# A change to a kernel

A Trainium2 kernel in raw Bass. Each change is traced through the code before it is run; then its result is given, and at the end why.

## The inputs

From the reference program:

~~~python
D_MODEL = 1024
BATCH = 1
SEQ = 512
DEPTH = 2
D_FF = 2816
MLA_HEADS = 4
MLA_NOPE_DIM = 64
MLA_ROPE_DIM = 32
MLA_V_DIM = 64
MLA_Q_LORA = 256
MLA_KV_LORA = 128
DIFF_HEADS = 4
DIFF_QK_DIM = 32
DIFF_V_DIM = 64
NSA_HEADS = 8
NSA_GROUPS = 2
NSA_DK = 64
NSA_DV = 64
CMP_BLOCK = 32
CMP_STRIDE = 16
CMP_HIDDEN = 256
SEL_BLOCK = 64
SEL_TOPK = 16
WINDOW = 512
NSA_Q_BLOCK = 64
ATTN_Q_BLOCK = 128
ROPE_THETA = 10000.0
EPS = 1e-6
NEG = -1e30
FORCE = 1e4
D_MIX = MLA_HEADS * MLA_V_DIM + DIFF_HEADS * DIFF_V_DIM + NSA_HEADS * NSA_DV
IN_SPLITS = (
    MLA_Q_LORA,
    MLA_KV_LORA,
    MLA_ROPE_DIM,
    DIFF_HEADS * 2 * DIFF_QK_DIM,
    DIFF_HEADS * 2 * DIFF_QK_DIM,
    DIFF_HEADS * DIFF_V_DIM,
    NSA_HEADS * NSA_DK,
    3 * 2 * NSA_GROUPS * NSA_DK,
    NSA_HEADS * 3,
)
N_IN = sum(IN_SPLITS)
DEPTH_2 = 1
GRID_W = 64
CTX_LEN = 256
RET_HEADS = 4
RET_DK = 128
RET_DV = 128
RET_CHUNK = 128
GLA_HEADS = 4
GLA_DK = 64
GLA_DV = 128
GLA_RANK = 16
GLA_TAU = 16.0
def setup_inputs(seed=0):
    out = dict(first_inputs(seed))
    for name, value in second_inputs(seed + 1).items():
        if name != "x":
            out[name + "_2"] = value
    return out
def setup_inputs(seed=0):
    import zlib
    import numpy as np
    out = dict(_drawn_inputs(seed))
    spreads = {}
    factors = {'ffn_norm_g': 3.142,
     'mix_norm_g': 2.919,
     'mla_q_norm_g': 8.0,
     'mla_kv_norm_g': 8.0,
     'diff_norm_g': 5.53,
     'nsa_cmp_pos': 8.0,
     'nsa_cmp_b1': 8.0,
     'nsa_gate_b': 8.0,
     'norm1_w_2': 6.953,
     'norm2_w_2': 2.717,
     'ret_norm_w_2': 8.0,
     'gla_norm_w_2': 7.958,
     'norm3_w_2': 7.591}
    for name, (base, spread) in spreads.items():
        noise = np.random.default_rng([zlib.crc32(name.encode()), seed]).standard_normal(out[name].shape)
        drawn = base * np.exp(spread * noise) if base else spread * noise
        out[name] = jnp.asarray(drawn.astype(out[name].dtype))
    for name, factor in factors.items():
        out[name] = (out[name] * factor).astype(out[name].dtype)
    return out
~~~

## The kernel

This version passes the check below. Parts that the changes do not touch are left out, as marked.

~~~python
from contextlib import ExitStack
import numpy as np
import concourse.bass as bass
from concourse import mybir
F32 = mybir.dt.float32
F32R = mybir.dt.float32r
BF16 = mybir.dt.bfloat16
ALU = mybir.AluOpType
ACT = mybir.ActivationFunctionType
AX_X = mybir.AxisListType.X
P = 128
D = 1024
KD = D // P
T = 512
TT = T // P
# ... lines 16 to 20 left out
EPS = 1e-6
SLOTS = 4
SLOT = KD * P
PARTS = ((0, 8), (8, 8), (16, 6))
FFN_SLOTS = 2 * NF + KD * len(PARTS)
MLA_H, MLA_NOPE, MLA_ROPE = 4, 64, 32
MLA_QK = MLA_NOPE + MLA_ROPE
MLA_QR, MLA_KVR = 256, 128
DIFF_H, DIFF_QK = 4, 32
NSA_H, NSA_G = 8, 2
DV = 64
CMP_BLOCK, CMP_STRIDE, CMP_HID = 32, 16, 256
NC = (T - CMP_BLOCK) // CMP_STRIDE + 1
# ... lines 34 to 48 left out
PROJ_SLOTS = ROW_S0 + N_R
# ... lines 50 to 53 left out
ADA_SLOTS = N_MOD * KD // DEPTH
# ... lines 55 to 63 left out
UNIT_MAPS = ([[("mla", h, 0), ("mla", h + 1, 0)] for h in (0, 2)]
             + [[("diff", h, m), ("diff", h + 1, m)] for h in (0, 2) for m in range(2)]
             + [[(kind, c, 0), (kind, NSA_H // NSA_G + (c ^ 1), 0)] for c in range(NSA_H // NSA_G) for kind in ("slc", "win")])
UN = len(UNIT_MAPS)
NU = UN * TT
# ... lines 69 to 94 stand in the diff
GLA_H, GLA_DK, GLA_RANK, GLA_TAU = 4, 64, 16, 16.0
PAIRS = GLA_H // 2
GRID_W = 64
# ... lines 98 to 100 left out
IN_2.update(rk_ctx=IN_2["rk"], gk_ctx=IN_2["gk"])
# ... lines 102 to 111 left out
for _s, (_kind, _j, _k0, _nk, _n) in enumerate(SLOTS_2):
# ... lines 113 to 143 left out
    def __init__(self, sem, per_layer, start=0):
        self.sem, self.per_layer, self.start = sem, per_layer, start
    def __call__(self, layer, n):
        return self.sem, layer * self.per_layer + (self.start + n)
def build(nc, a, out):
    ctx = ExitStack()
    with ctx:
        top = [(nc.sbuf_base + 63) // 64 * 64]
        def put(name, shape, dt=F32):
            t = nc.alloc_sbuf_tensor_at(name, shape, dt, offset=top[0])
            size = int(np.prod(shape[1:])) * (2 if dt == BF16 else 4)
            top[0] += (size + 31) // 32 * 32
            assert top[0] <= nc.sbuf_usable_end, (name, top[0])
            return t
        def sem(name):
            return ctx.enter_context(nc.semaphore(name))
        def signal(name, per_layer, start=0):
            return Signal(sem(name), per_layer, start)
        x_lat = put("x_lat", [P, KD, T])
        w_raw = put("w_raw", [P, SLOTS, SLOT])
        w_hi = put("w_hi", [P, SLOTS, SLOT], F32R)
        w_lo = put("w_lo", [P, SLOTS, SLOT], F32R)
        h_at = top[0]
        h_hi = put("h_hi", [P, KD, T], F32R)
        h_lo = put("h_lo", [P, KD, T], F32R)
        squares_at = top[0]
        squares = put("squares", [P, 2, TC])
        normed_at = top[0]
        normed = put("normed", [P, 2, TC])
        rstd_at = top[0]
# ... lines 174 to 179 left out
        eps = put("eps", [P, 1])
# ... lines 181 to 222 left out
        q_diff = put("q_diff", [P, 2, T])
# ... lines 224 to 253 left out
        tok_cmp = nc.alloc_sbuf_tensor_at("tok_cmp", [P, 2, T], F32, offset=zone + 4 * 2 * MLA_H * T)
        top[0] = zone + 4 * (2 * MLA_H * T + TT * MLA_H * DV + 2 * 2 * T + TT * 2 * P + 4 * T + 2 * T + 2 * TT * P)
        cmp_p = put("cmp_p", [P, NSA_H, CMP_BLOCK])
        cmp_pt = put("cmp_pt", [P, 2, P])
        probs_t_1 = put("probs_t_1", [P, 2, T])
        assert top[0] <= zone + 4 * (2 * MLA_H * T + TT * MLA_H * DV + 2 * 2 * T + TT * 2 * P + 4 * T + 2 * T + 2 * TT * P + 2 * CMP_BLOCK * CMP_BLOCK // 2 + 2 * T)
# ... lines 260 to 271 stand in the diff
        res = put("res", [P, 3, KD, 2])
        log_decay = put("log_decay", [P, 2, RET_H])
        log_steps = put("log_steps", [P, 4, 2 * RET_H])
# ... lines 275 to 297 left out
        def over(name, shape, at, dt=F32):
# ... lines 299 to 325 left out
        psum = ctx.enter_context(nc.psum_tensor("psum", [P, 8, 512], F32))
# ... lines 327 to 335 left out
        lo_ready = sem("lo_ready")
        slot_used = sem("slot_used")
# ... lines 338 to 350 left out
        LAYER_Y = 2 * len(PARTS) * KD + MIX_Y
        x_updated = signal("x_updated", LAYER_Y, KD)
# ... lines 353 to 379 left out
        hid_ready = signal("hid_ready", 2)
        cmp_kv_done = signal("cmp_kv_done", 1)
# ... lines 382 to 388 stand in the diff
        probs_t_act = signal("probs_t_act", NU)
        probs_t_dve = signal("probs_t_dve", NU)
        o_done = signal("o_done", NU)
        factor_ready = signal("factor_ready", NU)
        probs_ready = signal("probs_ready", NU)
        ada_read = signal("ada_read", ADA_SLOTS)
        ada_turned = signal("ada_turned", ADA_SLOTS // 2)
        cmp_step = signal("cmp_step", 7 * TT + 2)
        cmp_exp = signal("cmp_exp", TT)
# ... lines 398 to 408 stand in the diff
        mod_done = sem("mod_done")
        block2_loaded = sem("block2_loaded")
# ... lines 411 to 476 left out
        def slot_of(layer, s):
            return layer * (LAYER_SLOTS // SLOTS) + s // SLOTS, s % SLOTS
# ... lines 479 to 482 left out
        MIX_S0, MIX_Y0 = FFN_SLOTS, len(PARTS) * KD
        OUT_S0 = MIX_S0 + PROJ_SLOTS
# ... lines 485 to 493 left out
        def key_values(kind, h, m):
            if kind == "mla":
                return (lambda i: q_mla[0:MLA_QK, h, i]), (lambda n: k_mla[0:MLA_QK, h, 0:n]), (lambda b: v_mla[:, b, h * DV:(h + 1) * DV])
            if kind == "diff":
                r, c = 32 * ((2 * h + m) % 4), (2 * h + m) // 4
                return (lambda i: q_diff[r:r + 32, c, i]), (lambda n: k_diff[r:r + 32, c, 0:n]), (lambda b: v_diff[:, b, h * DV:(h + 1) * DV])
            g, c = h // 4, h % 4
            k, v = (k_slc, v_slc) if kind == "slc" else (k_win, v_win)
            r = DV * g
            return (lambda i: q_nsa[r:r + DV, c, i]), (lambda n: k[r:r + DV, 0:n]), (lambda b: v[:, b, r:r + DV])
        def ada_loaded(layer, n):
# ... lines 505 to 524 stand in the diff
            sp.dma_start(ident[:], a["c_ident"]).then_inc(x_rows_loaded, 16)
            sp.dma_start(x_rows[:], a["x"][0].rearrange("(t p) d -> p t d", p=P)).then_inc(x_rows_loaded, 16)
            sp.dma_start(ones[:], a["c_ones"]).then_inc(consts_loaded, 16)
# ... lines 528 to 547 left out
            def load_slot(turn, pos, dst, src):
                sp.wait_ge(lo_ready, turn * SLOTS + (pos + 1))
# ... lines 550 to 689 left out
        def _(pool):
# ... lines 691 to 697 left out
            def attention(layer):
                for u in range(NU):
# ... lines 700 to 702 left out
                    for m, (kind, h, second) in enumerate(UNIT_MAPS[u % UN]):
                        rows, inv = probs[:, u % 3, m, 0:n], scaled_inv[:, 2 * u + m:2 * u + m + 1]
# ... lines 705 to 729 left out
        def _(act):
# ... lines 731 to 743 left out
            def norm_statistics(layer, v, y, groups, done=0, bank=0):
# ... lines 745 to 747 left out
                for g, (x, o, n) in enumerate(groups):
                    last = nc.scalar.activation(rstd[:, o:o + n], psum[:, bank + g, 0:n], ACT.Abs_reciprocal_sqrt,
                                                bias=eps[:, 0:1], scale=-1.0 / D)
                last.then_inc(std_ready.sem, 1)
                act.wait_ge(*std_ready(layer, 2 * v + 1))
                nc.scalar.activation(squares[:, 0, 0:groups[-1][1] + groups[-1][2]], rstd[:, 0:groups[-1][1] + groups[-1][2]], ACT.Square,
                                     scale=(0.5 / D) ** 0.5).then_inc(std_ready.sem, 1)
# ... lines 755 to 817 left out
            def mixer_projections(layer):
# ... lines 819 to 842 left out
                for s in range(N_T):
# ... lines 844 to 853 left out
                    if kind in ROPED or kind == "ng":
                        if ropes >= 2:
                            act.wait_ge(*roped(layer, ropes - 1))
                        scale = DV ** -0.5 if kind == "nq" else DIFF_QK ** -0.5 if kind == "dq" else 1.0
# ... lines 858 to 870 left out
                    if s == 3:
                        act.wait_ge(*latent_sum(layer, 1))
                        nc.scalar.activation(rstd[:, 0:T], psum[:, 2, :], ACT.Sqrt, bias=eps[:, 0:1],
                                             scale=1.0 / MLA_QR).then_inc(latent_std.sem, 1)
                    if s == 4:
                        act.wait_ge(*latent_sum(layer, 2))
                        nc.scalar.activation(squares[:, 0, 0:T], psum[:, 3, :], ACT.Sqrt, bias=eps[:, 0:1],
                                             scale=1.0 / MLA_KVR).then_inc(latent_std.sem, 1)
# ... lines 879 to 885 left out
                for s in range(N_T, ROW_S0):
# ... lines 887 to 890 left out
                    for n in range(n0, n0 + 2) if s < ROW_S0 - 1 else range(n0, LATE_ITEMS):
                        if n in SLOT_ENDS:
                            used(s)
                        else:
                            act.wait_ge(*item_done(layer, n + 1 - sum(e < n for e in SLOT_ENDS)))
# ... lines 896 to 923 left out
            def attention(layer):
                def last_high(i):
                    act.wait_ge(*o_done(layer, (i + 1) * UN))
                    nc.scalar.activation(h_hi[:, 4:8, TILE_AT[i] * P:(TILE_AT[i] + 1) * P], psum[:, 7, :].rearrange("p (c q) -> p c q", c=4),
                                         ACT.Copy).then_inc(o_hi_ready.sem, 1)
                for t in range(NU + X_LAG):
                    i, step = divmod(t, UN)
                    u = t - X_LAG
                    if u >= 0:
                        act.wait_ge(*probs_turned(layer, 2 * u + 1))
                        if u >= 2:
                            act.wait_ge(*o_done(layer, u - 1))
                        n = (TILE_AT[u // UN] + 1) * P
                        nc.scalar.activation(probs_t[u % 2][:, 0, 0:n], psum[:, 4, 0:n], ACT.Copy).then_inc(probs_t_act.sem, 1)
                    if t < NU:
                        act.wait_ge(*max_ready(layer, t + 1))
                        tile = TILE_AT[i]
                        n = (tile + 1) * P
# ... lines 942 to 948 stand in the diff
                        if step == AT_CMP_EXP:
                            act.wait_ge(*cmp_step(layer, 2 + 7 * i + 3))
                            nc.scalar.activation(cmp_p[:, :, 0:NC], cmp_p[:, :, 0:NC], ACT.Exp).then_inc(cmp_exp.sem, 1)
                        if step == AT_LAST and i:
                            last_high(i - 1)
                        if step == AT_FIRST:
# ... lines 955 to 972 stand in the diff
                    split(turn, pos)
                    if c:
                        xg_high(layer, 2, FFN_Y0[1], c - 1, lambda c: layer_gains[:, KD + c:KD + c + 1])
                        square(layer, 2, FFN_Y0[1], c - 1, [(x_lat, 0, T)])
            act.wait_ge(eps_set, 1)
            rows = [(x_lat, 0, T)]
            for c in range(KD - 1):
                square(0, 0, 0, c, rows)
# ... lines 981 to 1011 left out
            for s in range(len(SLOTS_2)):
                outs = [o for o in OUTS_2 if o[0] == s]
                turn, pos = slot_of(LAST, S_MIX2 + s)
                for i, (_, kind, j, t, b) in enumerate(outs):
                    bank = psum[:, b, :]
                    if i == len(outs) - 1 or kind == "gates":
                        act.wait_ge(slot_used, turn * SLOTS + SLOTS + pos + 1)
# ... lines 1019 to 1078 left out
            nc.scalar.activation(chunk_decay[:], psum[:, 2, 0:(TT + TCT) * PAIRS * 4].rearrange("p (n o) -> p n o", o=2), ACT.Exp,
                                 scale=1.0 / GLA_TAU).then_inc(totals_ready, 1)
            copies = 0
            def copy_states(t):
                nonlocal copies
                for way in range(2):
# ... lines 1085 to 1089 left out
                    for r in range(2):
                        rows = slice(GLA_DK * r, GLA_DK * (r + 1))
# ... lines 1092 to 1094 left out
            for t in range(TT + TCT):
# ... lines 1096 to 1098 left out
                nc.scalar.activation(gk_dec[:, t % 2, :, :], psum[:, 4 + t % 2, :].rearrange("p (w n) -> p w n", w=2), ACT.Exp,
                                     scale=1.0 / GLA_TAU).then_inc(suffix_exp, 1)
# ... lines 1101 to 1112 left out
            for n, c, p in units():
# ... lines 1114 to 1116 left out
                nc.scalar.activation(factors[:, n % 2].rearrange("p l n -> p (l n)"), psum[:, 0:4, :].rearrange("p b n -> p (b n)"), ACT.Exp,
                                     scale=1.0 / GLA_TAU).then_inc(factor_exp, 1)
# ... lines 1119 to 1160 left out
        def _(dve):
# ... lines 1162 to 1291 left out
            def mixer_projections(layer):
# ... lines 1293 to 1310 left out
                def block_taps(v):
# ... lines 1312 to 1316 left out
                    def place(g, odd, x):
                        rows = slice(DV * odd, DV * (odd + 1))
# ... lines 1319 to 1340 left out
                nc.vector.tensor_scalar(diff_gain[:], diff_gain[:], lam_layer[:, 1:2], None, ALU.mult).then_inc(lam_step.sem, 1)
                dve.wait_ge(*pos_turned(layer, 1))
                nc.vector.tensor_copy(pos_cols[:], psum[:, 7, 0:2 * CMP_BLOCK]).then_inc(pos_ready.sem, 1)
                root_kv = squares[:, 0, 0:T]
                for n, root in enumerate((rstd[:, 0:T], root_kv)):
                    dve.wait_ge(*latent_std(layer, n + 1))
                    nc.vector.reciprocal(root, root).then_inc(turn_read.sem, 1)
                    events += 1
                dve.wait_ge(*turn_read(layer, 2))
                def latent_low(c):
                    dve.wait_ge(*latent_hi_ready(layer, c + 1))
                    nc.vector.tensor_tensor(latents_lo[:, c, :], normed[:, c % 2, 0:T], latents_hi[:, c, :].bitcast(F32),
                                            ALU.subtract).then_inc(latent_lo_ready.sem, 1)
# ... lines 1354 to 1362 left out
                nc.vector.scalar_tensor_tensor(lam_stats[:, 4:5], lam_stats[:, 3:4], lam_layer[:, 0:1], lam_stats[:, 2:3],
                                               ALU.subtract, ALU.subtract).then_inc(lam_step.sem, 1)
# ... lines 1365 to 1376 left out
                nc.vector.tensor_tensor(gates[:], psum[:, 2 + events % 2, :].rearrange("p (t n) -> p t n", t=TT)[:, :, GATE_AT:P],
                                        gate_bias[:].rearrange("p (o n) -> p o n", o=1).broadcast_to([P, TT, 3 * NSA_H]),
                                        ALU.add).then_inc(turn_read.sem, 1)
# ... lines 1380 to 1384 left out
                nc.vector.tensor_scalar(gates[:], gates[:], 1.0, None, ALU.add).then_inc(gate_step.sem, 1)
                dve.wait_ge(*gate_step(layer, 1))
                nc.vector.reciprocal(gates[:], gates[:]).then_inc(gate_step.sem, 1)
            def cmp_softmax(layer, i):
                n = 2 + 7 * i
# ... lines 1390 to 1400 stand in the diff
                nc.vector.tensor_reduce(cmp_stats[:, 0, :], scores, AX_X, ALU.max).then_inc(cmp_step.sem, 1)
                dve.wait_ge(*cmp_step(layer, n + 2))
                nc.vector.tensor_tensor(scores, scores, wide(cmp_stats[:, 0, :]), ALU.subtract).then_inc(cmp_step.sem, 1)
            def cmp_sums(layer, i):
                n = 2 + 7 * i
                dve.wait_ge(*cmp_exp(layer, i + 1))
                nc.vector.tensor_reduce(cmp_stats[:, 1, :], cmp_p[:, :, 0:NC], AX_X, ALU.add).then_inc(cmp_step.sem, 1)
                dve.wait_ge(*cmp_step(layer, n + 4))
                nc.vector.reciprocal(cmp_stats[:, 1, :], cmp_stats[:, 1, :]).then_inc(cmp_step.sem, 1)
                dve.wait_ge(*cmp_step(layer, n + 5))
                nc.vector.tensor_tensor(cmp_stats[:, 2, :], cmp_stats[:, 1, :],
                                        gates[:, TILE_AT[i], :].rearrange("p (h b) -> p h b", b=3)[:, :, 0], ALU.mult).then_inc(cmp_step.sem, 1)
                dve.wait_ge(*cmp_step(layer, n + 6))
                nc.vector.tensor_scalar(cmp_stats[:, 2, :], cmp_stats[:, 2, :], cmp_any[:, 0:1] if TILE_AT[i] == 0 else 1.0, None,
                                        ALU.mult).then_inc(cmp_step.sem, 1)
            def cmp_turn(layer, i):
                dve.wait_ge(*cmp_turned(layer, i + 1))
                if i:
                    dve.wait_ge(*o_done(layer, (i - 1) * UN + FIRST_NSA + 7))
                nc.vector.tensor_copy(cmp_pt[:], psum[:, 4, 0:2 * P].rearrange("p (g q) -> p g q", g=2)).then_inc(cmp_pt_ready.sem, 1)
# ... lines 1421 to 1427 stand in the diff
                dve.wait_ge(*cmp_step(layer, 1))
                nc.vector.memset(cmp_stats[:], 0.0).then_inc(cmp_step.sem, 1)
                dve.wait_ge(*cmp_step(layer, 2))
# ... lines 1431 to 1438 stand in the diff
                    if 0 <= u < NU:
                        dve.wait_ge(*probs_turned(layer, 2 * u + 2))
                        if u >= 2:
                            dve.wait_ge(*o_done(layer, u - 1))
                        n = (TILE_AT[u // UN] + 1) * P
                        nc.vector.tensor_copy(probs_t[u % 2][:, 1, 0:n], psum[:, 5, 0:n]).then_inc(probs_t_dve.sem, 1)
                    u = t - 1
                    if 0 <= u < NU:
                        dve.wait_ge(*exp_ready(layer, u + 1))
                        cols = slice(2 * u, 2 * u + 2)
                        nc.vector.reciprocal(scaled_inv[:, cols], exp_sum[:, cols]).then_inc(factor_ready.sem, 1)
                    if t - 1 in ADA_AT:
# ... lines 1451 to 1453 left out
                        nc.vector.tensor_tensor(mod[:, :, at], psum[:, ada_bank(n), 2 * P:4 * P].rearrange("p (a g) -> p g a", a=2)[:, 0:2, :], mod[:, :, at],
                                                ALU.add).then_inc(ada_read.sem, 1)
                    if t < NU:
                        at = slice(TILE_AT[i] * P, (TILE_AT[i] + 1) * P)
                        if step == AT_CMP_TURN:
                            cmp_turn(layer, i)
                        if step == AT_CMP:
                            cmp_softmax(layer, i)
                        if step == AT_CMP_EXP:
                            cmp_sums(layer, i)
# ... lines 1464 to 1499 stand in the diff
                        norm_add(layer, 2, c - 1, T)
            for c in range(KD - 1):
# ... lines 1502 to 1527 left out
            def final_norm(v, gain):
                norm_add(LAST, v, KD - 1, T)
                inverse_root(LAST, v, [(0, T)])
                for c in range(KD):
                    nc.vector.scalar_tensor_tensor(x_lat[:, c, :], x_lat[:, c, :], gain(c), rstd[:, 0:T], ALU.mult, ALU.mult).then_inc(x_updated.sem, 1)
# ... lines 1533 to 1563 left out
            steps = 2
# ... lines 1565 to 1708 left out
        def _(pe):
# ... lines 1710 to 1725 left out
            def dense(pos, k0, nk, rhs, outs, before=None):
                for k in range(nk):
                    if before is not None:
                        before(k)
                    for m, (w, r) in enumerate(((w_hi, 0), (w_hi, 1), (w_lo, 0))):
                        for g, dst in enumerate(outs):
                            last = nc.tensor.matmul(dst, w[:, pos, k * P:(k + 1) * P], rhs[g][r](k0 + k),
                                                    start=k == 0 and m == 0, stop=k == nk - 1 and m == 2)
                return last
# ... lines 1735 to 1795 left out
            def mixer_projections(layer):
# ... lines 1797 to 1872 left out
                for n in range(LATE_ITEMS):
# ... lines 1874 to 1897 left out
                    last.then_inc(slot_used if n in SLOT_ENDS else item_done.sem, 1)
# ... lines 1899 to 1919 left out
                for q in range(N_R):
                    weights(ROW_S0 + q)
                    pos = (ROW_S0 + q) % SLOTS
                    for t in range(TT):
# ... lines 1924 to 1927 left out
                        if t == TT - 1:
                            last.then_inc(slot_used, 1)
                        elif q == N_R - 1:
                            last.then_inc(rows_done.sem, 1)
            def attention(layer):
                pe.wait_ge(*copied(layer, ITEMS))
                pe.wait_ge(*roped(layer, EVENTS - 5))
                pe.wait_ge(*turn_read(layer, EVENTS))
                pe.wait_ge(*cmp_kv_ready(layer, 1))
                pe.wait_ge(cond_ready, 2)
# ... lines 1938 to 1949 stand in the diff
                        for m in range(2):
# ... lines 1951 to 1963 stand in the diff
                        for b in range(2):
                            at = (2 + b) * P
                            last = nc.tensor.matmul(psum[:, ada_bank(n), at:at + 2], mod_rows[:, b * P:(b + 1) * P], cond_sum[:], start=True, stop=True)
                        last.then_inc(ada_turned.sem, 1)
                    u = t - X_LAG
                    if 0 <= u < NU:
                        pe.wait_ge(*probs_ready(layer, u + 1))
                        x = TURN_AT["unit", u]
                        for m in range(2):
# ... lines 1973 to 1976 left out
                            for b in range(TILE_AT[u // UN] + 1):
                                last = nc.tensor.transpose(psum[:, 4 + m, b * P:(b + 1) * P], probs[:, u % 3, m, b * P:(b + 1) * P], ident[:])
                            last.then_inc(probs_turned.sem, 1)
                    if t < NU:
                        if step == AT_CMP_TURN:
                            pe.wait_ge(*cmp_scaled(layer, i + 1))
                            pe.wait_ge(*first_turn_read(layer, TURN_AT["cmp", i] - 1))
                            for g in range(NSA_G):
                                last = nc.tensor.transpose(psum[:, 4, g * P:(g + 1) * P],
                                                           cmp_p[:, 4 * g:4 * g + 4, :].rearrange("p h n -> p (h n)"), ident[:])
                            last.then_inc(cmp_turned.sem, 1)
# ... lines 1988 to 2010 stand in the diff
                                nc.tensor.matmul(o_place(kind, h), v_cmp[:, g, c * DV:(c + 1) * DV], cmp_pt[:, g, :], start=True, stop=False)
                        for b in range(TILE_AT[j] + 1):
# ... lines 2013 to 2020 left out
                    if t < NU and step == AT_FIRST + 1:
                        for half in range(2):
                            rows = slice(half * DV, (half + 1) * DV)
                            last = nc.tensor.matmul(psum[rows, 6, 0:2 * P], ones[rows, rows], diff_sq[rows, :], start=True, stop=True)
                        last.then_inc(diff_sum.sem, 1)
                    if t in ADA_AT:
# ... lines 2027 to 2034 stand in the diff
                                last = nc.tensor.matmul(psum[k * COND_M:(k + 1) * COND_M, ada_bank(n), 0:2 * P], cond[:, half * ADA_K + k, :],
# ... lines 2036 to 2049 stand in the diff
                norm_sums(layer, 1, [(0, T)])
                mixer_projections(layer)
                attention(layer)
# ... lines 2053 to 2076 left out
            for s, (kind, j, k0, nk, cols) in enumerate(SLOTS_2):
                turn, pos = slot_of(LAST, S_MIX2 + s)
                pe.wait_ge(lo_ready, turn * SLOTS + (SLOTS + pos + 1))
# ... lines 2080 to 2197 left out
            def gla_scores(n, c, p, half):
# ... lines 2199 to 2203 left out
                for i in range(4):
                    level = 4 * half + i
                    for r in range(2):
                        rows = slice(GLA_DK * r, GLA_DK * (r + 1))
# ... lines 2208 to 2211 left out
            def gla_output(n, c, p):
# ... lines 2213 to 2215 left out
                for r in range(2):
                    rows = slice(GLA_DK * r, GLA_DK * (r + 1))
# ... lines 2218 to 2268 left out
def rope_table(dim):
    inv = np.float32(10000.0) ** (-np.arange(0, dim, 2, dtype=np.float32) / np.float32(dim))
    ang = (np.arange(T, dtype=np.float32)[:, None] * inv[None, :]).astype(np.float32)
    rows = np.arange(P) % (dim // 2)
# ... lines 2273 to 2347 left out
~~~

## The check

Each version is built for the chip and then run in the instruction-level simulator with its race detector on. The run must end, and the outputs must be finite and agree with the reference within bounds. A version can fail by a data race, a semaphore race, a deadlock, NaN or inf, wrong values, a read of memory that it has not written, or a refusal by the build. The simulator fills memory that was never written with NaN and refuses most reads of bytes that still belong to an earlier tile.

## Change 1, to the kernel above

~~~diff
--- before.py
+++ after.py
@@ -69,26 +69,21 @@
 MAPS = 2 * NU
 FIRST_NSA = 2 + DIFF_H
 TILE_AT = (3, 0, 2, 1)
-ADA_STEPS = [UN * i + at for i, steps in enumerate(((0, 2, 5, 7, 9), (1, 5, 8), (1, 3, 5, 7, 9), (1, 3, 5, 7, 9))) for at in steps]
+ADA_STEPS = [UN * i + at for i, steps in enumerate(((0, 2, 4, 6, 8, 13), (3, 6, 9), (3, 5, 7, 9, 13), (3, 5, 7, 9))) for at in steps]
 ADA_AT = {t: n for n, t in enumerate(ADA_STEPS)}
 ADA_K = KD // 2
 ADA_RING = 3
 COND_M = 32
 assert len(ADA_AT) == ADA_SLOTS // 2 and max(ADA_AT) + 1 < NU + 5 and ADA_SLOTS % ADA_RING == 0 and ADA_K * COND_M == P
-AT_CMP, AT_CMP_EXP, AT_CMP_TURN, AT_FIRST, AT_ROOT, AT_DIFF, AT_LAST = 1, 2, 6, 10, 12, 13, 4
+AT_CMP, AT_CMP_EXP, AT_CMP_TURN, AT_FIRST, AT_SUMS, AT_LAST = 1, 2, 6, 10, 12, 4
 X_LAG, O_LAG = 3, 4
-SCORE_ORDER, TURN_ORDER = [], []
+TURN_ORDER = []
 for _t in range(NU + X_LAG):
     _i, _s = divmod(_t, UN)
-    if _t < NU:
-        SCORE_ORDER.append(("unit", _t))
-        if _s == AT_CMP:
-            SCORE_ORDER.append(("cmp", _i))
     if _t >= X_LAG:
         TURN_ORDER.append(("unit", _t - X_LAG))
     if _t < NU and _s == AT_CMP_TURN:
         TURN_ORDER.append(("cmp", _i))
-SCORE_AT = {item: n for n, item in enumerate(SCORE_ORDER)}
 TURN_AT = {item: n for n, item in enumerate(TURN_ORDER)}
 MIX_Y = KD
 RET_H, RET_DK = 4, 128
@@ -260,12 +255,11 @@
         top[0] = latents_at
         probs = put("probs", [P, 3, 2, T])
         probs_t = (put("probs_t_0", [P, 2, T]), probs_t_1)
-        o_diff = put("o_diff", [P, 2 * P])
-        diff_out = put("diff_out", [P, 2 * P])
+        diff_outer = put("diff_outer", [P, 2, 2 * P])
         lam_products = put("lam_products", [P, 2 * DIFF_QK])
         diff_gain = put("diff_gain", [P, 1])
-        mod_rows, diff_sq, diff_root = (nc.alloc_sbuf_tensor_at(name, [P, 2 * P], F32, offset=rstd_at + 4 * 2 * P * i)
-                                        for i, name in enumerate(("mod_rows", "diff_sq", "diff_root")))
+        diff_rows = nc.alloc_sbuf_tensor_at("diff_rows", [P, 3, 2 * P], F32, offset=rstd_at)
+        mod_rows, diff_sq = diff_rows[:, 0, :], diff_rows[:, 1, :]
         top[0] = rope_at
         grid = put("grid", [P, 2, T])
         mod_gain = put("mod_gain", [P, 3, KD, 2])
@@ -382,7 +376,7 @@
         cmp_kv_ready = signal("cmp_kv_ready", 1)
         gate_exp = signal("gate_exp", 1)
         gate_step = signal("gate_step", 2)
-        scores_done = signal("scores_done", NU + TT)
+        scores_done = signal("scores_done", NU + 2 * TT)
         max_ready = signal("max_ready", NU)
         exp_ready = signal("exp_ready", NU)
         probs_turned = signal("probs_turned", 2 * NU)
@@ -398,11 +392,12 @@
         cmp_turned = signal("cmp_turned", TT)
         cmp_pt_ready = signal("cmp_pt_ready", TT)
         cmp_scaled = signal("cmp_scaled", TT)
-        diff_step = signal("diff_step", 3 * TT)
+        diff_step = signal("diff_step", 5)
         diff_sum = signal("diff_sum", TT)
-        diff_std = signal("diff_std", 2 * TT)
-        o_hi_ready = signal("o_hi_ready", 3 * TT)
-        o_lo_ready = signal("o_lo_ready", 3 * TT)
+        diff_squared = signal("diff_squared", TT)
+        diff_moved = signal("diff_moved", TT + 3)
+        o_hi_ready = signal("o_hi_ready", 2 * TT + 2)
+        o_lo_ready = signal("o_lo_ready", 2 * TT + 2)
         log_step = sem("log_step")
         key_step = sem("key_step")
         cond_ready = sem("cond_ready")
@@ -505,20 +500,31 @@
             return aux_loaded[n % ADA_RING](layer, (2 * AUX_V // AUX_RING + n // ADA_RING + 1) * 16)
         def ada_used(layer, n):
             return aux_used(layer, 2 * AUX_V + n)
-        def scores_read(layer, n):
-            kind, of = SCORE_ORDER[n]
-            return exp_ready(layer, of + 1) if kind == "unit" else cmp_step(layer, 2 + 7 * of + 1)
         def first_turn_read(layer, n):
             kind, of = TURN_ORDER[n]
             return probs_t_act(layer, of + 1) if kind == "unit" else cmp_pt_ready(layer, of + 1)
-        def score_banks(item):
-            return 2 * (SCORE_AT[item] % 2)
+        def score_banks(u):
+            return 2 * (u % 2)
+        def unit_scores_done(layer, u):
+            return scores_done(layer, u + 1 + 2 * ((u + UN - 1 - AT_CMP) // UN))
+        def cmp_scores_done(layer, i, g):
+            return scores_done(layer, i * UN + AT_CMP + 1 + 2 * i + g + 1)
+        def diff_sums(tile):
+            return diff_outer[:, tile // 3, :] if tile in (0, 3) else diff_rows[:, 2 * (tile - 1), :]
+        def by_tiles(x, outer):
+            x = x.rearrange("p u n -> p (u n)").rearrange("p (t n) -> p t n", t=TT)
+            return x[:, 0:4:3, :] if outer else x[:, 1:3, :]
+        def sums_by_tiles(outer):
+            return diff_outer[:] if outer else diff_rows[:, 0:3:2, :]
         def o_place(kind, h):
             k = {"mla": 0, "diff": MLA_H, "slc": MLA_H + DIFF_H, "win": MLA_H + DIFF_H}[kind] + h
             half, chunk = k % 2, k // 2
             return psum[half * DV:(half + 1) * DV, 6 + chunk // 4, chunk % 4 * P:(chunk % 4 + 1) * P]
+        def mixed_bank(c):
+            return 0 if c == 1 else 6 + c % 2
         def ada_bank(n):
-            return 6 if ADA_STEPS[n] % UN < AT_LAST else 7
+            pos, step = divmod(ADA_STEPS[n], UN)
+            return 6 if step > AT_SUMS or pos and step < AT_LAST else 7
         block = ctx.enter_context(nc.Block())
         @block.sync
         def _(sp):
@@ -942,7 +948,7 @@
                         for m in range(2):
                             if m and u >= 0:
                                 act.wait_ge(*probs_turned(layer, 2 * u + 2))
-                            last = nc.scalar.activation(probs[:, t % 3, m, 0:n], psum[:, score_banks(("unit", t)) + m, 0:n], ACT.Exp,
+                            last = nc.scalar.activation(probs[:, t % 3, m, 0:n], psum[:, score_banks(t) + m, 0:n], ACT.Exp,
                                                         bias=neg_max[:, 2 * t + m:2 * t + m + 1], accum_out=exp_sum[:, 2 * t + m:2 * t + m + 1])
                         last.then_inc(exp_ready.sem, 1)
                         at = slice(tile * P, (tile + 1) * P)
@@ -955,18 +961,24 @@
                             act.wait_ge(*o_done(layer, i * UN + FIRST_NSA))
                             if i:
                                 act.wait_ge(*diff_sum(layer, i))
-                            nc.scalar.activation(diff_sq[:], psum[:, 6, 2 * P:4 * P], ACT.Square).then_inc(diff_std.sem, 1)
+                            nc.scalar.activation(diff_sq, psum[:, 6, 2 * P:4 * P], ACT.Square).then_inc(diff_squared.sem, 1)
                             nc.scalar.activation(h_hi[:, 0:2, at], psum[:, 6, 0:2 * P].rearrange("p (c q) -> p c q", c=2),
                                                  ACT.Copy).then_inc(o_hi_ready.sem, 1)
-                        if step == AT_ROOT:
+                        if step == AT_SUMS:
                             act.wait_ge(*diff_sum(layer, i + 1))
-                            if i:
-                                act.wait_ge(*diff_step(layer, 3 * i))
-                            nc.scalar.activation(diff_root[:], psum[:, 6, 0:2 * P], ACT.Sqrt, bias=eps[:, 0:1], scale=1.0 / DV).then_inc(diff_std.sem, 1)
-                        if step == AT_DIFF:
-                            act.wait_ge(*diff_step(layer, 3 * i + 3))
-                            nc.scalar.activation(h_hi[:, 2:4, at], diff_out[:].rearrange("p (c q) -> p c q", c=2), ACT.Copy).then_inc(o_hi_ready.sem, 1)
+                            nc.scalar.activation(diff_sums(tile), psum[:, 6, 0:2 * P],
+                                                 ACT.Copy, scale=-1.0).then_inc(diff_moved.sem, 1)
+                act.wait_ge(*diff_moved(layer, TT))
+                act.wait_ge(*probs_turned(layer, 2 * NU - 2))
+                for outer in range(2):
+                    nc.scalar.activation(by_tiles(probs[:, (NU - 3) % 3], outer), sums_by_tiles(outer), ACT.Abs_reciprocal_sqrt, bias=eps[:, 0:1],
+                                         scale=-1.0 / DV).then_inc(diff_moved.sem, 1)
                 last_high(TT - 1)
+                act.wait_ge(*diff_moved(layer, TT + 2))
+                nc.scalar.activation(probs[:, (NU - 2) % 3], probs[:, (NU - 3) % 3], ACT.Square, scale=(0.5 / DV) ** 0.5).then_inc(diff_moved.sem, 1)
+                for c in range(2):
+                    act.wait_ge(*diff_step(layer, 4 + c))
+                    nc.scalar.activation(h_hi[:, 2 + c, :], probs[:, (NU - 1) % 3, c, :], ACT.Copy).then_inc(o_hi_ready.sem, 1)
             def mixer_output(layer):
                 for c in range(KD):
                     turn, pos = slot_of(layer, OUT_S0 + SLOTS + c)
@@ -1390,11 +1402,11 @@
                 scores = cmp_p[:, :, 0:NC]
                 def wide(x):
                     return x.rearrange("p (h o) -> p h o", o=1).broadcast_to([P, NSA_H, NC])
-                dve.wait_ge(*scores_done(layer, SCORE_AT["cmp", i] + 1))
+                dve.wait_ge(*cmp_scores_done(layer, i, 1))
                 if i:
                     dve.wait_ge(*cmp_turned(layer, i))
                 for g in range(NSA_G):
-                    last = nc.vector.tensor_tensor(scores[:, 4 * g:4 * g + 4, :], psum[:, score_banks(("cmp", i)) + g, 0:4 * CMP_BLOCK].rearrange("p (h n) -> p h n", h=4)[:, :, 0:NC],
+                    last = nc.vector.tensor_tensor(scores[:, 4 * g:4 * g + 4, :], psum[:, 6, g * 4 * CMP_BLOCK:(g + 1) * 4 * CMP_BLOCK].rearrange("p (h n) -> p h n", h=4)[:, :, 0:NC],
                                                    cmp_mask[:, TILE_AT[i], :].rearrange("p (o n) -> p o n", o=1).broadcast_to([P, 4, NC]), ALU.add)
                 last.then_inc(cmp_step.sem, 1)
                 dve.wait_ge(*cmp_step(layer, n + 1))
@@ -1421,7 +1433,7 @@
             def attention(layer):
                 def last_low(i):
                     at = slice(TILE_AT[i] * P, (TILE_AT[i] + 1) * P)
-                    dve.wait_ge(*o_hi_ready(layer, 3 * i + 3))
+                    dve.wait_ge(*o_hi_ready(layer, 2 * i + 2))
                     nc.vector.tensor_tensor(h_lo[:, 4:8, at], psum[:, 7, :].rearrange("p (c q) -> p c q", c=4),
                                             h_hi[:, 4:8, at].bitcast(F32), ALU.subtract).then_inc(o_lo_ready.sem, 1)
                 nc.vector.memset(cmp_p[:], 0.0).then_inc(cmp_step.sem, 1)
@@ -1431,8 +1443,8 @@
                 for t in range(NU + O_LAG + 1):
                     i, step = divmod(t, UN)
                     if t < NU:
-                        b = score_banks(("unit", t))
-                        dve.wait_ge(*scores_done(layer, SCORE_AT["unit", t] + 1))
+                        b = score_banks(t)
+                        dve.wait_ge(*unit_scores_done(layer, t))
                         nc.vector.tensor_reduce(neg_max[:, 2 * t:2 * t + 2], psum[:, b:b + 2, 0:(TILE_AT[i] + 1) * P], AX_X, ALU.max,
                                                 negate=True).then_inc(max_ready.sem, 1)
                     u = t - X_LAG
@@ -1464,36 +1476,37 @@
                         if step == AT_LAST and i:
                             last_low(i - 1)
                         if step == AT_FIRST:
-                            dve.wait_ge(*o_hi_ready(layer, 3 * i + 1))
-                            if i:
-                                dve.wait_ge(*diff_step(layer, 3 * i))
-                            nc.vector.tensor_copy(o_diff[:], psum[:, 6, 2 * P:4 * P]).then_inc(diff_step.sem, 1)
+                            dve.wait_ge(*o_hi_ready(layer, 2 * i + 1))
+                            nc.vector.tensor_copy(q_diff[:, :, at], psum[:, 6, 2 * P:4 * P].rearrange("p (c q) -> p c q", c=2))
                             nc.vector.tensor_tensor(h_lo[:, 0:2, at], psum[:, 6, 0:2 * P].rearrange("p (c q) -> p c q", c=2),
                                                     h_hi[:, 0:2, at].bitcast(F32), ALU.subtract).then_inc(o_lo_ready.sem, 1)
-                        if step == AT_ROOT:
-                            dve.wait_ge(*diff_std(layer, 2 * i + 2))
-                            nc.vector.reciprocal(diff_root[:], diff_root[:]).then_inc(diff_step.sem, 1)
-                            dve.wait_ge(*diff_step(layer, 3 * i + 2))
-                            if i:
-                                dve.wait_ge(*o_hi_ready(layer, 3 * i - 1))
-                                dve.wait_ge(*o_lo_ready(layer, 3 * i - 1))
-                            nc.vector.scalar_tensor_tensor(diff_out[:], o_diff[:], diff_gain[:, 0:1], diff_root[:], ALU.mult, ALU.mult).then_inc(diff_step.sem, 1)
-                        if step == AT_DIFF:
-                            dve.wait_ge(*o_hi_ready(layer, 3 * i + 2))
-                            nc.vector.tensor_tensor(h_lo[:, 2:4, at], diff_out[:].rearrange("p (c q) -> p c q", c=2),
-                                                    h_hi[:, 2:4, at].bitcast(F32), ALU.subtract).then_inc(o_lo_ready.sem, 1)
                     if t in ADA_AT:
                         n = ADA_AT[t]
                         dve.wait_ge(*ada_used(layer, 2 * n + 2))
                         if n:
                             dve.wait_ge(*ada_turned(layer, n))
-                        nc.vector.tensor_copy(mod_rows[:], psum[:, ada_bank(n), 0:2 * P]).then_inc(ada_read.sem, 1)
+                        nc.vector.tensor_copy(mod_rows, psum[:, ada_bank(n), 0:2 * P]).then_inc(ada_read.sem, 1)
                 last_low(TT - 1)
+                root, half_square, out = (probs[:, (NU - n) % 3] for n in (3, 2, 1))
+                dve.wait_ge(*diff_moved(layer, TT + 3))
+                for outer in range(2):
+                    nc.vector.scalar_tensor_tensor(by_tiles(half_square, outer), sums_by_tiles(outer), -DV * EPS, by_tiles(half_square, outer),
+                                                   ALU.add, ALU.mult).then_inc(diff_step.sem, 1)
+                dve.wait_ge(*diff_step(layer, 2))
+                nc.vector.scalar_tensor_tensor(root, half_square, 1.5, root, ALU.add, ALU.mult).then_inc(diff_step.sem, 1)
+                dve.wait_ge(*diff_step(layer, 3))
+                dve.wait_ge(*o_lo_ready(layer, 2 * TT - 1))
+                for c in range(2):
+                    nc.vector.scalar_tensor_tensor(out[:, c, :].rearrange("p (t q) -> p t q", t=TT), q_diff[:, c, :].rearrange("p (t q) -> p t q", t=TT), diff_gain[:, 0:1],
+                                                   root.rearrange("p u n -> p (u n)").rearrange("p (t c q) -> p c t q", t=TT, c=2)[:, c], ALU.mult, ALU.mult).then_inc(diff_step.sem, 1)
+                for c in range(2):
+                    dve.wait_ge(*o_hi_ready(layer, 2 * TT + c + 1))
+                    nc.vector.tensor_tensor(h_lo[:, 2 + c, :], out[:, c, :], h_hi[:, 2 + c, :].bitcast(F32), ALU.subtract).then_inc(o_lo_ready.sem, 1)
             def mixer_output(layer):
                 for c in range(KD):
                     turn, pos = slot_of(layer, OUT_S0 + c)
                     dve.wait_ge(slot_used, turn * SLOTS + (SLOTS + pos + 1))
-                    nc.vector.tensor_tensor(x_lat[:, c, :], psum[:, 6 + c % 2, :], x_lat[:, c, :], ALU.add).then_inc(x_updated.sem, 1)
+                    nc.vector.tensor_tensor(x_lat[:, c, :], psum[:, mixed_bank(c), :], x_lat[:, c, :], ALU.add).then_inc(x_updated.sem, 1)
                     if c >= 1:
                         xg_low(layer, 2, c - 1, lambda c: layer_gains[:, KD + c:KD + c + 1])
                     if c >= 2:
@@ -1938,12 +1951,11 @@
                 for t in range(NU + O_LAG + 1):
                     i, step = divmod(t, UN)
                     if t < NU:
-                        v = SCORE_AT["unit", t]
-                        if v >= 2:
-                            pe.wait_ge(*scores_read(layer, v - 2))
+                        if t >= 2:
+                            pe.wait_ge(*exp_ready(layer, t - 1))
                         tile = TILE_AT[i]
                         n = (tile + 1) * P
-                        banks = [psum[:, score_banks(("unit", t)) + m, :] for m in range(2)]
+                        banks = [psum[:, score_banks(t) + m, :] for m in range(2)]
                         for m, head in enumerate(UNIT_MAPS[step]):
                             q, k, _ = key_values(*head)
                             nc.tensor.matmul(banks[m][:, 0:n], q(slice(tile * P, (tile + 1) * P)), k(n), start=True, stop=False)
@@ -1951,13 +1963,17 @@
                             last = nc.tensor.matmul(banks[m][:, n - P:n], ident_b[:], causal_b[:], start=False, stop=True)
                         last.then_inc(scores_done.sem, 1)
                         if step == AT_CMP:
-                            pe.wait_ge(*scores_read(layer, SCORE_AT["cmp", i] - 2))
-                            for c in range(NSA_H // NSA_G):
-                                for g in range(NSA_G):
-                                    rows = slice(DV * g, DV * (g + 1))
-                                    last = nc.tensor.matmul(psum[:, score_banks(("cmp", i)) + g, c * CMP_BLOCK:c * CMP_BLOCK + NC],
+                            if i:
+                                pe.wait_ge(*diff_moved(layer, i))
+                                pe.wait_ge(*ada_read(layer, 2 * sum(at < t - 1 for at in ADA_STEPS)))
+                            for g in range(NSA_G):
+                                rows = slice(DV * g, DV * (g + 1))
+                                if g:
+                                    pe.wait_ge(*cmp_scores_done(layer, i, 0))
+                                for c in range(NSA_H // NSA_G):
+                                    last = nc.tensor.matmul(psum[:, 6, (4 * g + c) * CMP_BLOCK:(4 * g + c) * CMP_BLOCK + NC],
                                                             q_nsa[rows, c, tile * P:(tile + 1) * P], k_cmp[rows, :], start=True, stop=True)
-                            last.then_inc(scores_done.sem, 1)
+                                last.then_inc(scores_done.sem, 1)
                     if t - 1 in ADA_AT:
                         n = ADA_AT[t - 1]
                         pe.wait_ge(*ada_read(layer, 2 * n + 1))
@@ -1988,23 +2004,21 @@
                         if step == AT_FIRST:
                             pe.wait_ge(*cmp_pt_ready(layer, i + 1))
                             if i:
-                                pe.wait_ge(*o_lo_ready(layer, 3 * i))
+                                pe.wait_ge(*o_lo_ready(layer, 2 * i))
                             n = sum(at <= t for at in ADA_STEPS)
                             if n:
                                 pe.wait_ge(*ada_read(layer, 2 * n))
                     if t < NU and step == AT_FIRST + 1:
-                        pe.wait_ge(*diff_std(layer, 2 * i + 1))
-                        pe.wait_ge(*diff_step(layer, 3 * i + 1))
-                        pe.wait_ge(*o_lo_ready(layer, 3 * i + 1))
+                        pe.wait_ge(*diff_squared(layer, i + 1))
+                        pe.wait_ge(*o_lo_ready(layer, 2 * i + 1))
                     u = t - O_LAG
                     if 0 <= u < NU:
                         j, at = divmod(u, UN)
                         pe.wait_ge(*probs_t_act(layer, u + 1))
                         pe.wait_ge(*probs_t_dve(layer, u + 1))
                         if at == 0:
-                            if j:
-                                pe.wait_ge(*diff_std(layer, 2 * j))
-                            pe.wait_ge(*ada_read(layer, 2 * sum(n <= t for n in ADA_STEPS)))
+                            pe.wait_ge(*cmp_step(layer, 2 + 7 * j + 1))
+                            pe.wait_ge(*ada_read(layer, 2 * sum(n < t for n in ADA_STEPS)))
                         for kind, h, _ in UNIT_MAPS[at]:
                             if kind == "slc":
                                 g, c = h // 4, h % 4
@@ -2027,8 +2041,12 @@
                         n = ADA_AT[t]
                         if n:
                             pe.wait_ge(*ada_read(layer, 2 * n))
-                        if i:
-                            pe.wait_ge(*(diff_std(layer, 2 * i) if ada_bank(n) == 6 else o_lo_ready(layer, 3 * i)))
+                        if step > AT_SUMS:
+                            pe.wait_ge(*diff_moved(layer, i + 1))
+                        elif ada_bank(n) == 6:
+                            pe.wait_ge(*cmp_step(layer, 2 + 7 * i + 1))
+                        elif i:
+                            pe.wait_ge(*o_lo_ready(layer, 2 * i))
                         for half in range(2):
                             pe.wait_ge(*ada_loaded(layer, 2 * n + half))
                             for k in range(ADA_K):
@@ -2036,14 +2054,26 @@
                                                         ada_raw[:, (2 * n + half) % ADA_RING, k * 2 * P:(k + 1) * 2 * P], start=half == 0, stop=half == 1)
                             last.then_inc(aux_used.sem, 1)
             def mixer_output(layer):
-                pe.wait_ge(*o_lo_ready(layer, 3 * TT))
                 pe.wait_ge(*ada_read(layer, ADA_SLOTS))
-                for c in range(KD):
+                pe.wait_ge(*diff_moved(layer, TT))
+                for part, ready in ((0, o_lo_ready(layer, 2 * TT - 1)), (2, o_lo_ready(layer, 2 * TT)), (1, o_lo_ready(layer, 2 * TT + 2))):
+                    pe.wait_ge(*ready)
+                    ks = (range(0, 2), range(2, 4), range(4, KD))[part]
+                    for c in range(2):
+                        turn, pos = slot_of(layer, OUT_S0 + c)
+                        if part == 0:
+                            pe.wait_ge(lo_ready, turn * SLOTS + (SLOTS + pos + 1))
+                        for k in ks:
+                            for m, (w, r) in enumerate(((w_hi, 0), (w_hi, 1), (w_lo, 0))):
+                                last = nc.tensor.matmul(psum[:, mixed_bank(c), :], w[:, pos, k * P:(k + 1) * P], lat[r](k),
+                                                        start=k == 0 and m == 0, stop=k == 3 and m == 2)
+                        if part == 1:
+                            last.then_inc(slot_used, 1)
+                for c in range(2, KD):
                     turn, pos = slot_of(layer, OUT_S0 + c)
                     pe.wait_ge(lo_ready, turn * SLOTS + (SLOTS + pos + 1))
-                    if c >= 2:
-                        pe.wait_ge(*x_updated(layer, MIX_Y0 + c - 1))
-                    dense(pos, 0, KD, [lat], [psum[:, 6 + c % 2, :]]).then_inc(slot_used, 1)
+                    pe.wait_ge(*x_updated(layer, MIX_Y0 + c - 1))
+                    dense(pos, 0, KD, [lat], [psum[:, mixed_bank(c), :]]).then_inc(slot_used, 1)
             lat, xg = halves(h_hi, h_lo), halves(xg_hi, xg_lo)
             with pe.Fori(0, DEPTH) as layer:
                 late_ffn(layer, 0, FFN_S0[0], FFN_N0[0], FFN_Y0[0])
~~~

### Trace

1. Hunks in order.
 - `ADA_STEPS` is respaced; `AT_ROOT`/`AT_DIFF` give way to `AT_SUMS = 12`; `SCORE_ORDER` goes.
 - `o_diff` and `diff_out` become `diff_outer [P,2,2P]`. One `diff_rows [P,3,2P]` sits at `rstd_at`, with `mod_rows` and `diff_sq` as views.
 - `scores_done`, `diff_step`, `diff_squared`, `diff_moved`, `o_hi_ready` and `o_lo_ready` get new totals.
 - Helpers: score banks by parity, tile views, `mixed_bank`, `ada_bank`.
 - ACT: negated sums are moved out; the root is taken at the end in `probs` slots.
 - DVE: compressed scores come from bank 6, raw diff outputs go to `q_diff`, a Newton tail is added.
 - PE: compressed scores go to bank 6 in two halves; waits change; the first two mixer chunks are split into three parts.

2. Constants: `UN` = 2+4+8 = 14, `NU` = 56. ADA steps are 0,2,4,6,8,13 / 17,20,23 / 31,33,35,37,41 / 45,47,49,51. That is 18 = `ADA_SLOTS // 2`, and the last is below `NU + 5`. The smallest gap is 2, so each turn at t+1 precedes the next step. Bank 6 gets 13, 17, 31, 41, 45; bank 7 the rest. `diff_outer` is as large as the two buffers it replaces, and `diff_rows` spans the same 3*2P words as the three old tensors, so no space sum is due.

3. `scores_done` counts. Unit 0 waits for 1, unit 1 for 2; `(2+12)//14 = 1`, so unit 2 waits for 5 (3 units + 2 halves). Unit 15: `27//14 = 1`, 18. Unit 16: 21. Compressed i=1: 14+1+1+2+g+1 = 19+g, after unit 15's 18. The total 56+8 matches the signal. Score banks `2*(u%2)` wait for `exp_ready(t-1)`, which is unit t-2's exp, itself behind the DVE maximum.

4. Can the two halves of compressed scores collide in bank 6? They use rows 0:64 and 64:128, two row tiles, and the Trainium skill's PSUM page says row tiles may not access one bank at once. The line `pe.wait_ge(*cmp_scores_done(layer, i, 0))` stands between them, and DVE waits for half 1 before reading. Columns `(4*g+c)*32` reach 256; DVE reads 31 of each 32, exactly those written.

5. Bank 6 through a tile boundary, i=1. Sums of tile 0 are copied by ACT at t=12 (`diff_moved` 1). ADA at t=13 waits `diff_moved(i+1)` = 1. Its turn at t=14 waits `ada_read(2n+1)`. The compressed scores at t=15 wait `diff_moved(1)` and `ada_read` for every step below 14, so both reads of step 13 are over. ADA at t=17 waits `cmp_step(2+7+1)`, the DVE read. O of unit 14 at t=18 waits the same and both reads of t=17. For i=0 ADA is all in bank 7 until 13; O at t=4 waits `cmp_step` 3. Ordered.

6. Bank 7. Tile 0's ADA ends with step 8, turned at t=9, and `AT_FIRST` waits `ada_read(2*n)` before the first NSA output at t=10. Later tiles wait `o_lo_ready(2*i)`. That count runs F0, L0, F1, L1 and so on, so 2i is L(i-1). The first bank 7 use is now t=0 rather than t=5; the printed waits cover `pos_ready`'s neighbourhood only partly, as the projection banks are left out. The printed entry waits include `turn_read(EVENTS)`, `copied(ITEMS)` and `cmp_kv_ready`; nothing printed shows a reader remaining.

7. Is `mod_rows` overwritten too early? Tile 1 is last (i=3) and its sums go to `diff_rows[:,0]`, which is `mod_rows`. The last ADA copy is t=51, its PE turn t=52, and the sums matmul t=53. ACT's write at t=54 waits `diff_sum(layer, 4)`, incremented after the turn, and the skill's TensorE page has matmuls complete in program order. Closed. Tile 2 goes to row 2, which nobody else uses; tiles 3 and 0 to `diff_outer`.

8. `q_diff[:, :, at]` overwritten with outputs: tile i's diff queries are read by PE at steps 2..5. DVE writes after `o_hi_ready(2*i+1)`, which ACT raises after `o_done(i*UN+6)`. Only this tile's columns are touched. PE's sums into bank 6 wait `diff_squared` and `o_lo_ready(2*i+1)`, the latter issued after the copy on DVE. The tail read is same-engine read-after-write, for which the skill's VectorE page demands a semaphore; `dve.wait_ge(*o_lo_ready(layer, 2 * TT - 1))` = F3 supplies it.

9. The tail's slots: 53%3 = 2 for root, 54%3 = 0 for half square, 55%3 = 1 for out. ACT waits `probs_turned` 110 = units 0..54, so slots 2 and 0 are free. DVE has waited 112 at t=58, before `out`. `by_tiles` writes t-blocks 0,3 then 1,2, all 1024 columns, matching `diff_outer[tile//3]` and rows 0,2. Square waits `diff_moved(TT+2)`; DVE waits TT+3; total 7 matches.

10. Values. Matmul sums are positive (the old code took Sqrt of them), stored as -S. Root argument: S/DV+eps. Square: r²·0.5/DV. `(-S - DV*EPS)` times that is -0.5·r²·(S/DV+eps); adding 1.5 and multiplying by r is a Newton step. `diff_step` 1, 2, wait 2, 3, wait 3, then 4, 5, as ACT's `4 + c` expects. Layout `(t c q)` matches the (c q) columns of bank 6.

11. Tail `o_hi_ready`: F3=7, L3=8, then 9 and 10, as `2*TT+c+1` waits; `o_lo_ready` ends at 10. No cycle: `last_high` needs only O of unit 55, which PE issues without the tail.

12. `mixer_output`: parts 0, 2, 1 wait for 7, 8, 10. Start is at k=0, stop at k=3, the last issued. Chunk 0 is in bank 6, chunk 1 in bank 0. Is bank 0 free? Its last scores are unit 54; `diff_moved(TT)` comes after that exp on ACT. Chunks 2 and 3 wait for one and two `x_updated`, so banks 6 and 7 are free; 4 onward follow the same parity. `slot_used` rises in order c=0, 1. Later bank 0 use on PE follows the c=7 wait for six updates, past chunk 1's read.

13. Forecast: the counts, banks and formulas close. The riskiest new access is the tile 1 sums over `mod_rows`, closed by `act.wait_ge(*diff_sum(layer, i + 1))`; bank 7 at t=0 keeps a small doubt because its earlier users are left out. A pass is expected.

Verdict before the run: it passes the check (chance of passing: 83 in 100).

### Result

The version passed the check. It also gave the right result on a Trainium2 chip.

## Why change 1 passed

A near version failed with a data race:

~~~text
RaceCondition: Single-core race (core 0)
WRITE(diff_raw_139) without proper synchronization with prior op WRITE(ada_raw_166) that updates aux_loaded0 to 144, but this WRITE only waited on aux_loaded0 >= 128. The prior op is SDMA packets on HWDGE queue of SP (qSPDynamicHW) engines 0,1,2,3,4,5,6,7,8,9,10,11,12,13,14,15 (#180 on engine 0).
[cut]
~~~

From that version to this one (the hunks that bear on the fault; one other is left out):

~~~diff
--- before.py
+++ after.py
@@ -256,10 +256,9 @@
         probs = put("probs", [P, 3, 2, T])
         probs_t = (put("probs_t_0", [P, 2, T]), probs_t_1)
+        diff_outer = put("diff_outer", [P, 2, 2 * P])
         lam_products = put("lam_products", [P, 2 * DIFF_QK])
         diff_gain = put("diff_gain", [P, 1])
-        mod_rows, diff_sq = (nc.alloc_sbuf_tensor_at(name, [P, 2 * P], F32, offset=rstd_at + 4 * 2 * P * i)
-                                        for i, name in enumerate(("mod_rows", "diff_sq")))
-        diff_raw = nc.alloc_sbuf_tensor_at("diff_raw", [P, 2, T], F32, offset=squares_at)
-        diff_sums = nc.alloc_sbuf_tensor_at("diff_sums", [P, 2, T], F32, offset=normed_at)
+        diff_rows = nc.alloc_sbuf_tensor_at("diff_rows", [P, 3, 2 * P], F32, offset=rstd_at)
+        mod_rows, diff_sq = diff_rows[:, 0, :], diff_rows[:, 1, :]
         top[0] = rope_at
         grid = put("grid", [P, 2, T])
@@ -511,4 +510,11 @@
         def cmp_scores_done(layer, i, g):
             return scores_done(layer, i * UN + AT_CMP + 1 + 2 * i + g + 1)
+        def diff_sums(tile):
+            return diff_outer[:, tile // 3, :] if tile in (0, 3) else diff_rows[:, 2 * (tile - 1), :]
+        def by_tiles(x, outer):
+            x = x.rearrange("p u n -> p (u n)").rearrange("p (t n) -> p t n", t=TT)
+            return x[:, 0:4:3, :] if outer else x[:, 1:3, :]
+        def sums_by_tiles(outer):
+            return diff_outer[:] if outer else diff_rows[:, 0:3:2, :]
         def o_place(kind, h):
             k = {"mla": 0, "diff": MLA_H, "slc": MLA_H + DIFF_H, "win": MLA_H + DIFF_H}[kind] + h
@@ -956,20 +962,21 @@
                             if i:
                                 act.wait_ge(*diff_sum(layer, i))
-                            nc.scalar.activation(diff_sq[:], psum[:, 6, 2 * P:4 * P], ACT.Square).then_inc(diff_squared.sem, 1)
+                            nc.scalar.activation(diff_sq, psum[:, 6, 2 * P:4 * P], ACT.Square).then_inc(diff_squared.sem, 1)
                             nc.scalar.activation(h_hi[:, 0:2, at], psum[:, 6, 0:2 * P].rearrange("p (c q) -> p c q", c=2),
                                                  ACT.Copy).then_inc(o_hi_ready.sem, 1)
                         if step == AT_SUMS:
                             act.wait_ge(*diff_sum(layer, i + 1))
-                            nc.scalar.activation(diff_sums[:, :, at], psum[:, 6, 0:2 * P].rearrange("p (c q) -> p c q", c=2),
+                            nc.scalar.activation(diff_sums(tile), psum[:, 6, 0:2 * P],
                                                  ACT.Copy, scale=-1.0).then_inc(diff_moved.sem, 1)
                 act.wait_ge(*diff_moved(layer, TT))
                 act.wait_ge(*probs_turned(layer, 2 * NU - 2))
-                nc.scalar.activation(probs[:, (NU - 3) % 3], diff_sums[:], ACT.Abs_reciprocal_sqrt, bias=eps[:, 0:1],
-                                     scale=-1.0 / DV).then_inc(diff_moved.sem, 1)
+                for outer in range(2):
+                    nc.scalar.activation(by_tiles(probs[:, (NU - 3) % 3], outer), sums_by_tiles(outer), ACT.Abs_reciprocal_sqrt, bias=eps[:, 0:1],
+                                         scale=-1.0 / DV).then_inc(diff_moved.sem, 1)
                 last_high(TT - 1)
-                act.wait_ge(*diff_moved(layer, TT + 1))
+                act.wait_ge(*diff_moved(layer, TT + 2))
                 nc.scalar.activation(probs[:, (NU - 2) % 3], probs[:, (NU - 3) % 3], ACT.Square, scale=(0.5 / DV) ** 0.5).then_inc(diff_moved.sem, 1)
                 for c in range(2):
-                    act.wait_ge(*diff_step(layer, 3 + c))
+                    act.wait_ge(*diff_step(layer, 4 + c))
                     nc.scalar.activation(h_hi[:, 2 + c, :], probs[:, (NU - 1) % 3, c, :], ACT.Copy).then_inc(o_hi_ready.sem, 1)
             def mixer_output(layer):
@@ -1471,5 +1478,5 @@
                         if step == AT_FIRST:
                             dve.wait_ge(*o_hi_ready(layer, 2 * i + 1))
-                            nc.vector.tensor_copy(diff_raw[:, :, at], psum[:, 6, 2 * P:4 * P].rearrange("p (c q) -> p c q", c=2))
+                            nc.vector.tensor_copy(q_diff[:, :, at], psum[:, 6, 2 * P:4 * P].rearrange("p (c q) -> p c q", c=2))
                             nc.vector.tensor_tensor(h_lo[:, 0:2, at], psum[:, 6, 0:2 * P].rearrange("p (c q) -> p c q", c=2),
                                                     h_hi[:, 0:2, at].bitcast(F32), ALU.subtract).then_inc(o_lo_ready.sem, 1)
@@ -1479,15 +1486,18 @@
                         if n:
                             dve.wait_ge(*ada_turned(layer, n))
-                        nc.vector.tensor_copy(mod_rows[:], psum[:, ada_bank(n), 0:2 * P]).then_inc(ada_read.sem, 1)
+                        nc.vector.tensor_copy(mod_rows, psum[:, ada_bank(n), 0:2 * P]).then_inc(ada_read.sem, 1)
                 last_low(TT - 1)
                 root, half_square, out = (probs[:, (NU - n) % 3] for n in (3, 2, 1))
-                dve.wait_ge(*diff_moved(layer, TT + 2))
-                nc.vector.scalar_tensor_tensor(half_square, diff_sums[:], -DV * EPS, half_square, ALU.add, ALU.mult).then_inc(diff_step.sem, 1)
-                dve.wait_ge(*diff_step(layer, 1))
+                dve.wait_ge(*diff_moved(layer, TT + 3))
+                for outer in range(2):
+                    nc.vector.scalar_tensor_tensor(by_tiles(half_square, outer), sums_by_tiles(outer), -DV * EPS, by_tiles(half_square, outer),
+                                                   ALU.add, ALU.mult).then_inc(diff_step.sem, 1)
+                dve.wait_ge(*diff_step(layer, 2))
                 nc.vector.scalar_tensor_tensor(root, half_square, 1.5, root, ALU.add, ALU.mult).then_inc(diff_step.sem, 1)
-                dve.wait_ge(*diff_step(layer, 2))
+                dve.wait_ge(*diff_step(layer, 3))
                 dve.wait_ge(*o_lo_ready(layer, 2 * TT - 1))
                 for c in range(2):
-                    nc.vector.scalar_tensor_tensor(out[:, c, :], diff_raw[:, c, :], diff_gain[:, 0:1], root[:, c, :], ALU.mult, ALU.mult).then_inc(diff_step.sem, 1)
+                    nc.vector.scalar_tensor_tensor(out[:, c, :].rearrange("p (t q) -> p t q", t=TT), q_diff[:, c, :].rearrange("p (t q) -> p t q", t=TT), diff_gain[:, 0:1],
+                                                   root.rearrange("p u n -> p (u n)").rearrange("p (t c q) -> p c t q", t=TT, c=2)[:, c], ALU.mult, ALU.mult).then_inc(diff_step.sem, 1)
                 for c in range(2):
                     dve.wait_ge(*o_hi_ready(layer, 2 * TT + c + 1))
~~~

The place most likely to break was where the raw diff outputs and their sums wait until the tail. In the near version `diff_raw` lay at `squares_at` and `diff_sums` at `normed_at`. The race message names a write of `diff_raw` against an earlier DMA write of `ada_raw`: it waited for `aux_loaded0 >= 128` while that DMA takes the semaphore to 144. So `diff_raw` shared bytes with a live slot of the `ada_raw` ring; the placement of `ada_raw` itself is not printed.

This version writes `nc.vector.tensor_copy(q_diff[:, :, at], ...)`. `q_diff` is a `[P, 2, T]` tensor from a `put` of its own, and tile `at` of it is dead by then: ACT raises `o_hi_ready` only after `act.wait_ge(*o_done(layer, i * UN + FIRST_NSA))`, which follows that tile's diff scores.

The sums moved to `diff_outer`, a `put` in the region that starts at `latents_at`, and to rows 0 and 2 of `diff_rows` at `rstd_at`. Row 0 is also `mod_rows`, but tile 1 comes last in `TILE_AT`, after the final ADA turn at t=52, and `act.wait_ge(*diff_sum(layer, i + 1))` orders the write at t=54.

The rule, from the message: before compute overwrites bytes that a DMA on SP's queue wrote, it needs a wait from which the earlier DMA's completion follows; here `aux_loaded0 >= 128` fell short of 144.

The trace in hindsight. The forecast was right; steps 7 and 8 decided it, on the `mod_rows` row and on `q_diff`.

Step 6 is false at "Tile 0's ADA ends with step 8": the first position also has step 13, and `TILE_AT[0]` is 3. Step 13 uses bank 6, so bank 7's order stands. Step 5 likewise says "Sums of tile 0" for position 0.

Step 9 has the order wrong at "t-blocks 0,3 then 1,2": `for outer in range(2)` takes `outer` = 0 first, so blocks 1 and 2 are written before 0 and 3. All 1024 columns are still written before the waits pass, so nothing follows from it.

Step 12 says "chunk 1 in bank 0" only by `mixed_bank`, which is right.

Step 6 left bank 7 at t=0 open, on left-out lines; the pass settles it for the checker, and the chip run gave the right result. That no other buffer over the bytes of `diff_rows` or `q_diff` is live at that time also rested on left-out lines.

To carry over. When values are parked longer in reused memory, list every buffer placed over those bytes, DMA rings included, and find the wait that covers each one's last access before the new write.
